# A change to a kernel

A Trainium2 kernel in raw Bass. Each change is traced through the code before it is run; then its result is given, and at the end why.

## The inputs

From the reference program:

~~~python
D_MODEL = 1024
BATCH = 1
SEQ = 512
DEPTH = 2
HEAD_DIM = 64
N_GROUP_HEADS = 4
GROUP_WIDTH = N_GROUP_HEADS * HEAD_DIM
N_MIXERS = 4
MIX_WIDTH = N_MIXERS * GROUP_WIDTH
ROPE_THETA = 500000.0
ROPE_FRACTION = 4
RMS_EPS = 1e-6
MOBA_BLOCK = 256
MOBA_TOPK = 3
MOBA_Q_CHUNK = 16
RWKV_DECAY_LORA = 64
RWKV_A_LORA = 64
RWKV_GATE_LORA = 128
RWKV_LN_EPS = 64e-5
RWKV_SPLITS = [GROUP_WIDTH, RWKV_DECAY_LORA, GROUP_WIDTH, GROUP_WIDTH, RWKV_A_LORA, RWKV_GATE_LORA]
RWKV_WIDTH = sum(RWKV_SPLITS)
SGU_CHUNK = 128
DIFF_QK_DIM = HEAD_DIM // 2
DIFF_Q_BLOCK = 128
DIFF_SUBLN_EPS = 1e-5
A_COLS = 3 * GROUP_WIDTH
B_COLS = RWKV_WIDTH
C_COLS = 2 * GROUP_WIDTH
D_COLS = 3 * GROUP_WIDTH
IN_WIDTH = A_COLS + B_COLS + C_COLS + D_COLS
N_EXPERT_GROUPS = 4
EXPERTS_PER_GROUP = 8
N_EXPERTS = N_EXPERT_GROUPS * EXPERTS_PER_GROUP
EXPERT_TOPK = 2
EXPERT_FF = D_MODEL // 2
MOE_ROW_BLOCK = 128
kernel_name = 'hybrid_moba_rwkv7_sgu_diffattn_hmoe'
~~~

The reference program's inputs, by name, type and shape:

~~~text
x: float32 [1, 512, 1024]
norm1_g: float32 [2, 1024]
w_in: float32 [2, 1024, 3072]
rwkv_mu: float32 [2, 1024]
rwkv_w0: float32 [2, 256]
rwkv_w2: float32 [2, 64, 256]
rwkv_a0: float32 [2, 256]
rwkv_a2: float32 [2, 64, 256]
rwkv_g2: float32 [2, 128, 256]
rwkv_kk: float32 [2, 256]
rwkv_ka: float32 [2, 256]
rwkv_rk: float32 [2, 4, 64]
rwkv_ln_g: float32 [2, 256]
rwkv_ln_b: float32 [2, 256]
sgu_ln_g: float32 [2, 256]
sgu_ln_b: float32 [2, 256]
sgu_w: float32 [2, 4, 128, 128]
sgu_b: float32 [2, 4, 128]
diff_lq1: float32 [2, 32]
diff_lk1: float32 [2, 32]
diff_lq2: float32 [2, 32]
diff_lk2: float32 [2, 32]
diff_subln_g: float32 [2, 64]
w_out: float32 [2, 1024, 1024]
norm2_g: float32 [2, 1024]
router_group_w: float32 [2, 1024, 4]
router_group_b: float32 [2, 4]
router_expert_w: float32 [2, 1024, 32]
router_expert_b: float32 [2, 32]
moe_w_gate: float32 [2, 32, 1024, 512]
moe_w_up: float32 [2, 32, 1024, 512]
moe_w_down: float32 [2, 32, 512, 1024]
final_g: float32 [1024]
~~~

## The kernel

This version passes the check below. Parts that the changes do not touch are left out, as marked.

~~~python
import math
from contextlib import ExitStack
import concourse.bass as bass
from concourse import mybir
import numpy as np
F32 = mybir.dt.float32
I32 = mybir.dt.int32
U8 = mybir.dt.uint8
ALU = mybir.AluOpType
ACT = mybir.ActivationFunctionType
AX = mybir.AxisListType
P = 128
SEQ, D, DEPTH = 512, 1024, 2
NT = SEQ // P
KD = D // P
HEADS, HD, GW = 4, 64, 256
NE, GROUPS, EPG, FF = 32, 4, 8, 512
KF = FF // P
CAP = 64
NOV = (2 * SEQ - NE) // CAP
ROWS = (NE + NOV) * CAP
ZB_N = 4
ZEROING = -(-(NE + NOV) // ZB_N) + -(-NOV // ZB_N)
NR = GROUPS + NE
BN = 512
NEG = -1.0e30
RMS_EPS, SUBLN_EPS, LN_EPS, RWKV_LN_EPS = 1e-6, 1e-5, 1e-5, 64e-5
LOG_DECAY = -math.exp(-0.5)
WARM = 24
UNITS_PER_STEP = [1] * 10 + [1, 0] * 3 + [0, 1] * 8 + [0] * 3
PAIRS = 2 * (SEQ // P)
LEVELS = [1, 2, 4, 8, 16, 32, 64]
def layout(fields):
    at, out = 0, {}
    for name, n in fields:
        out[name] = (at, n)
        at += n
    return out, at
CF, NCF = layout([("ident", P), ("zeros", 3 * P), ("causal", P), ("unit", 4 * P), ("head", P), ("ones", P),
                  ("cosA", NT * 8), ("sinA", NT * 8), ("cosD", NT * 4), ("sinD", NT * 4),
                  ("down4", GROUPS), ("down8", EPG), ("slot0", NE), ("hop", NE), ("blocks", NOV)])
PC, NPC = layout([("g1", KD), ("mu", 8), ("w0", 2), ("a0", 2), ("kk", 2), ("ka", 2), ("rk", 2),
                  ("lng", 2), ("lnb", 2), ("sgub", HEADS), ("g2", KD)])
PR, NPR = layout([("sgug", GW), ("sgub", GW), ("subln", HD), ("lq1", 32), ("lk1", 32), ("lq2", 32),
                  ("lk2", 32), ("lam", 1), ("oml", 1), ("rb", NR)])
def build(nc, x, w_in, w_out, pcol, prow, w2a2, g2, sguT, router, norm2_g, w_gate, w_up, w_down,
          final_g, cf, cm, out):
    ctx, of_layer = ExitStack(), ExitStack()
    with ctx:
        def sb(name, n, dt=F32):
            return ctx.enter_context(nc.sbuf_tensor(name, [P, n], dt))
        def view(t, lo, n, pat=None, **kw):
            v = t[:, lo:lo + n]
            return v.rearrange(pat, **kw) if pat else v
        sems = []
        def sem(name):
            sems.append(of_layer.enter_context(nc.semaphore(name)))
            return sems[-1]
        X = sb("X", NT * D)
        XNTb = sb("XNT", KD * SEQ)
        RING = sb("RING", 6 * 4096)
        TOK = sb("TOK", 4 * 2048)
        XSb = sb("XS", 8 * SEQ)
        SC = sb("SCAN", 4096)
# ... lines 65 to 68 left out
        OMU = sb("OMU", 8)
        OKA = sb("OKA", 2)
        RT = sb("ROUTER", KD * NR)
        SM = sb("SMALL", 300)
        IDX = sb("IDX", 8, I32)
        WT = sb("WT", 8)
        OVI = sb("OVI", NOV + 1, I32)
        PSALL = ctx.enter_context(nc.psum_tensor("banks", [P, 8 * BN], F32))
        PS = [PSALL[:, i * BN:(i + 1) * BN] for i in range(8)]
        def cst(name):
            lo, n = CF[name]
            return CFs[:, lo:lo + n]
        def pc(name, i):
            return PCs[:, PC[name][0] + i:PC[name][0] + i + 1]
        def pr(name):
            lo, n = PR[name]
            return PRs[:, lo:lo + n]
        X3 = X[:, :].rearrange("p (i d) -> p i d", i=NT)
        XNT = XNTb[:, :].rearrange("p (k t) -> p k t", k=KD)
        QKT = view(XNTb, 0, 2048, "p (j t) -> p j t", j=4)
        PB = view(XNTb, 2048, 2048, "p (b m t) -> p b m t", b=2, m=2)
        MT = view(XNTb, 0, 1024, "p (j t) -> p j t", j=2)
        SLOT = [RING[:, s * 4096:(s + 1) * 4096] for s in range(6)]
        SC0 = 3 * 4096
        XN = view(RING, SC0, 4096, "p (i d) -> p i d", i=NT)
        WORK = [view(RING, SC0 + 516 * i, 516) for i in range(7)]
        UB = view(RING, SC0, 4096, "p (u n) -> p u n", u=8)
        DB = view(RING, SC0 + 4096, 1024, "p (u n) -> p u n", u=8)
        EB = view(RING, SC0 + 5120, 1024, "p (u n) -> p u n", u=8)
        MB = view(RING, SC0 + 6144, 1024, "p (u n) -> p u n", u=8)
        FIN = [view(RING, SC0 + 6144 + 512 * i, 512) for i in range(2)]
        TT = view(RING, SC0 + 7168, 1536, "p (w m n) -> p w m n", w=3, m=4)
        ZB = view(RING, SC0 + 8704, 128)
        SA = view(RING, SC0 + 8832, 128)
        ST = view(RING, SC0 + 8960, 128)
        PT = view(RING, SC0 + 9088, 1024, "p (b t) -> p b t", b=2)
        Y = view(RING, SC0 + 10112, 1024, "p (c t) -> p c t", c=2)
        W2A2 = view(RING, SC0 + 11136, 256)
        G2 = view(RING, SC0 + 11392, 256)
        SGT = view(RING, SC0 + 11648, 512, "p (h t) -> p h t", h=HEADS)
        TK = [view(TOK, b * 2048, 2048, "p (i n) -> p i n", i=NT) for b in range(4)]
        QKV = {"A": TK[0], "D": TK[2]}
        BLOCK_TO = [TK[0], TK[1], TK[3], TK[2]]
        VAD, UV = TK[1], TK[3]
        OT = view(TOK, 0, 2048, "p (j t) -> p j t", j=4)
        PB2 = view(TOK, 2 * 2048, 2048, "p (b m t) -> p b m t", b=2, m=2)
        SUBSQ, SUBRS = TK[3][:, 0:2, GW:], TK[3][:, 2:4, GW:]
        zeros_then_causal = CFs[:, CF["zeros"][0]:CF["zeros"][0] + SEQ]
        def pbuf(m, n, h, a):
            if m == "A":
                return PB[:, n % 2, h, :]
            return (PB, PB2)[n % 2][:, h, a, :]
        XS = XSb[:, :].rearrange("p (g t) -> p g t", g=8)
        AR = view(SC, 0, 2048, "p (c m w t) -> p c m w t", c=2, m=4, w=2)
        BT = view(SC, 2048, 1024, "p (c t) -> p c t", c=2)
        KT = view(SC, 3072, 1024, "p (c t) -> p c t", c=2)
# ... lines 125 to 127 left out
        XR, ZT = view(TOK, 0, 1024), view(TOK, 4096, 1024)
        XT = view(TOK, 6144, KD * P, "p (k s) -> p k s", k=KD)
        HS = view(XSb, 0, 256)
        HID = view(XSb, 256, 256)
        HT = view(XSb, 512, 256, "p (j s) -> p j s", j=2)
        YS = [view(XSb, 1280 + b * 512, 512) for b in range(2)]
        YG = [view(TOK, n * 1024, 1024) for n in range(8)]
        RW = view(XSb, 3328, 768)
        PICKS = view(XSb, 1024, (NT + 2) * NE)
        small_at = [0]
        def small(n):
            lo = small_at[0]
            small_at[0] += n
            assert small_at[0] <= 300
            return SM[:, lo:lo + n]
# ... lines 143 to 148 left out
        xslots = nc.dram_tensor("x_slots", (ROWS, D), F32).ap()
        yslots = nc.dram_tensor("y_slots", (ROWS, D), F32).ap()
        xs_e = xslots.rearrange("(e s) d -> e s d", s=CAP)
        ys_e = yslots.rearrange("(e s) d -> e s d", s=CAP)
        def y_rows(e):
            return ys_e[bass.ds(e, 1)].rearrange("a s (n d) -> (a n) s d", n=2)
# ... lines 155 to 158 left out
        const_in = ctx.enter_context(nc.semaphore("const_in"))
        x_in = ctx.enter_context(nc.semaphore("x_in"))
        first_norm = ctx.enter_context(nc.semaphore("first_norm"))
        slots_zeroed = ctx.enter_context(nc.semaphore("slots_zeroed"))
        zero_tile = ctx.enter_context(nc.semaphore("zero_tile"))
        masks_made = ctx.enter_context(nc.semaphore("masks_made"))
        scattered = ctx.enter_context(nc.semaphore("scattered"))
        y2_stored = [ctx.enter_context(nc.semaphore(f"y2_stored{h}")) for h in range(2)]
        gathered = [ctx.enter_context(nc.semaphore(f"gathered{n}")) for n in range(8)]
        with nc.Block() as block:
            @block.sync
            def _(sp):
                sp.dma_start(X3, x.rearrange("b (i p) d -> p (b i) d", p=P)).then_inc(x_in, 16)
                sp.dma_start(CFs[:, :], cf).then_inc(const_in, 16)
                sp.dma_start(SLOT[5][:, 0:14 * P], cm).then_inc(const_in, 16)
                sp.wait_ge(const_in, 32)
            @block.vector
            def _(dve):
                dve.wait_ge(const_in, 32)
                nc.vector.tensor_copy(CMs[:, :], SLOT[5][:, 0:14 * P]).then_inc(masks_made, 1)
                dve.wait_ge(first_norm, 4)
                nc.vector.tensor_scalar(rs1, ss1, 1.0 / D, RMS_EPS, ALU.mult, ALU.add).then_inc(first_norm, 1)
                dve.wait_ge(first_norm, 6)
                nc.vector.reciprocal(rs1, rs1).then_inc(first_norm, 1)
            @block.scalar
            def _(act):
                act.wait_ge(x_in, 16)
                for i in range(NT):
                    nc.scalar.activation(XNTb[:, i * D:(i + 1) * D], X3[:, i, :], ACT.Square,
                                         accum_out=ss1[:, i:i + 1]).then_inc(first_norm, 1)
                act.wait_ge(first_norm, 5)
                nc.scalar.activation(rs1, rs1, ACT.Sqrt).then_inc(first_norm, 1)
            @block.gpsimd
            def _(pool):
                nc.gpsimd.memset(ZT, 0.0).then_inc(zero_tile, 1)
# ... lines 194 to 229 left out
        PROJ = ([("b", g) for g in range(8)] + [("t", (0, 0))] + [("l", n) for n in range(6)]
                + [("n", c) for c in range(2)] + [("t", (0, i)) for i in range(1, NT)]
                + [("t", (b, i)) for b in range(1, 4) for i in range(NT)])
        LATE = PROJ.index(("t", (1, 1)))
# ... lines 234 to 252 left out
        def run_mixers(**do):
            for kind, args in mixer_steps():
                if kind in do:
                    do[kind](*args)
        def copied(*group):
            return PROJ.index(group) - 7
        BLOCK_USED = [4, 8] + [PROJ.index(("t", (b, NT - 1))) + 1 for b in range(4)]
        def mixed(k):
            if k in (2, 3):
                return Y[:, k - 2, :]
            if k in (4, 5):
                return MT[:, k - 4, :]
            return OT[:, k if k < 2 else k - 4, :]
        with nc.Fori(0, DEPTH) as layer:
            with nc.Block() as block:
# ... lines 268 to 286 left out
                    def load(e, h, waits):
                        for m, v in enumerate((wg_v, wu_v, wd_v)):
                            s = (2 + 3 * h + m) % 6
                            sp.wait_ge(*waits[m])
                            src = v[bass.ds(layer * NE + e, 1)]
                            if m < 2:
                                sp.dma_start(SLOT[s], src.rearrange("a p n -> p (a n)")).then_inc(slot_full[s], 16)
                            else:
                                sp.dma_start(SLOT[s].rearrange("p (k d) -> p k d", k=KF),
                                             src.rearrange("a p k d -> p (a k) d")).then_inc(slot_full[s], 16)
# ... lines 297 to 299 left out
                    def load_rows(c):
                        sp.dma_start(XR, xs_2[bass.ds(c, 1)].rearrange("a s d -> s (a d)")).then_inc(rows_full, 16)
                    sp.wait_ge(rows_sent, 1)
                    load_rows(0)
                    with sp.Fori(1, NE // 2) as i:
                        sp.wait_ge(xt_ps, i)
                        load_rows(i)
                        for h in range(2):
                            e = 2 * i + h
                            load(e, h, [(gate_ps, e - 1), (up_ps, e - 1), (y2_ps, e - 1)])
                    sp.wait_ge(routed, 3)
                    nov = sp.value_load(OVI[0:1, NOV:NOV + 1], min_val=0, max_val=NOV)
                    sp.wait_ge(xt_ps, NE // 2)
                    sp.wait_ge(y2_ps, NE - 1)
                    sp.sem_inc(ov_free, 1)
                    with sp.If(nov > 0):
                        with sp.Fori(0, nov) as j:
                            e = sp.value_load(OVI[0:1, bass.ds(j, 1)], min_val=0, max_val=NE - 1)
                            w = layer * NE + e
                            sp.wait_ge(ov_free, j + 1)
                            sp.dma_start(XR[0:CAP, :], xs_e[bass.ds(j + NE, 1)].rearrange("a s d -> s (a d)")).then_inc(ov_rows, 16)
                            sp.dma_start(SLOT[2], wg_v[bass.ds(w, 1)].rearrange("a p n -> p (a n)")).then_inc(ov_in, 16)
                            sp.dma_start(SLOT[3], wu_v[bass.ds(w, 1)].rearrange("a p n -> p (a n)")).then_inc(ov_in, 16)
                            sp.dma_start(SLOT[4].rearrange("p (k d) -> p k d", k=KF),
                                         wd_v[bass.ds(w, 1)].rearrange("a p k d -> p (a k) d")).then_inc(ov_in, 16)
                            sp.wait_ge(ov_out, j + 1)
                            sp.dma_start(y_rows(j + NE), YS[0]).then_inc(ov_st, 16)
                            sp.wait_ge(ov_st, 16 * (j + 1))
                            sp.sem_inc(ov_free, 1)
                    sp.sem_inc(ov_end, 1)
                @block.tensor
                def _(pe):
                    mm, tr = nc.tensor.matmul, nc.tensor.transpose
                    ident = cst("ident")
                    for i in range(NT):
                        pe.wait_ge(n1_scaled, i + 1)
                        for k in range(KD):
                            last = tr(PS[k][:, i * P:(i + 1) * P], XN[:, i, k * P:(k + 1) * P], ident)
                            if i == NT - 1:
                                last.then_inc(n1_turned, 1)
                    def project(g):
                        kind, a = PROJ[g]
                        bank = PS[bank_of[g]]
                        before = [q for q in range(g) if bank_of[q] == bank_of[g]]
                        if before:
                            if before[-1] < 8:
                                pe.wait_ge(xs_mixed, before[-1] + 1)
                            else:
                                pe.wait_ge(proj_copied, before[-1] - 7)
                        if kind == "b":
                            n, j = g // 4, g % 4
                            if j == 0:
                                pe.wait_ge(slot_full[n], 16)
                            w = SLOT[n].rearrange("p (k n) -> p k n", k=KD)
                            for k in range(KD):
                                if g == 0:
                                    pe.wait_ge((n1_copied_a, n1_copied_v)[k % 2], k // 2 + 1)
                                last = mm(bank[:, :], w[:, k, j * P:(j + 1) * P], XNT[:, k, :], start=(k == 0), stop=(k == KD - 1))
                            last.then_inc(proj_ps, 1)
                        elif kind == "t":
                            b, i = a
                            n = b + 2
                            if i == 0:
                                pe.wait_ge(slot_full[n % 3], 16 * (n // 3 + 1))
                            w = SLOT[n % 3].rearrange("p (k n) -> p k n", k=KD)
                            for k in range(KD):
                                last = mm(bank[:, :], XNT[:, k, i * P:(i + 1) * P], w[:, k, :], start=(k == 0), stop=(k == KD - 1))
                            last.then_inc(proj_ps, 1)
                        elif kind == "n":
                            pe.wait_ge(kk_sq, a + 1)
                            mm(bank[:, :], cst("head"), WORK[5 + a][:, 0:SEQ], start=True, stop=True).then_inc(proj_ps, 1)
                        else:
                            w, c = divmod(a, 2)
                            cols = slice(c * P, (c + 1) * P)
                            if a == 0:
                                pe.wait_ge(params_in, 80)
                                pe.wait_ge(lora_in, 1)
                                pe.wait_ge(xs_mixed, 8)
                            if w == 0:
                                last = mm(bank[:, :], W2A2[0:64, cols], XS[0:64, 0, :], start=True, stop=True)
                            elif w == 1:
                                last = mm(bank[:, :], W2A2[64:128, cols], XS[64:128, 0, :], start=True, stop=True)
                            else:
                                pe.wait_ge(lora_in, 2)
                                last = mm(bank[:, :], G2[:, cols], XS[:, 5, :], start=True, stop=True)
                            last.then_inc(proj_ps, 1)
                    for g in range(LATE):
                        project(g)
                    def mix_positions():
                        pe.wait_ge(sgu_v, 1)
                        pe.wait_ge(sgu_w, 1)
                        for i in range(NT):
                            for h in range(HEADS):
                                last = mm(PS[6 + i // 2][:, (i % 2) * GW + h * HD:(i % 2) * GW + (h + 1) * HD],
                                          SGT[:, h, :], UV[:, i, GW + h * HD:GW + (h + 1) * HD], start=True, stop=True)
                        last.then_inc(sgu_ps, 1)
                    def rwkv(c, m, step):
                        s = mix[m]
                        head = lambda t, j: t[j * HD:(j + 1) * HD]
                        v = lambda ch, j: TT[:, 2, ch, j * HD:(j + 1) * HD]
                        hc = lambda j: slice(j * HD, (j + 1) * HD)
                        if step[0] == "P":
                            pe.wait_ge(scan_in, c + 1)
                            if c == 0:
                                pe.wait_ge(proj_copied, LATE - 8)
                            if c:
                                pe.wait_ge(mix["A"]["fin_in"], 4)
                            for u in range(2 * step[1], 2 * step[1] + 2):
                                ch, j = divmod(u, 2)
                                if u >= 2:
                                    pe.wait_ge(s["prod_masked"], u - 1)
                                bank, t = PS[1 + u % 2], slice(ch * P, (ch + 1) * P)
                                ar = head(AR[:, c, ch, :, :], j).rearrange("p w t -> p (w t)")
                                mm(bank[:, 0:256], head(BT[:, c, t], j), ar, start=True, stop=True)
                                mm(bank[:, 256:512], head(KT[:, c, t], j), ar, start=True, stop=True).then_inc(s["prod_ps"], 1)
                            for j in range(2 if step[1] == 3 else 0):
                                for ch in range(4):
                                    last = mm(PS[3 + j][:, ch * P:(ch + 1) * P], head(AR[:, c, ch, 0, :], j),
                                              head(BT[:, c, ch * P:(ch + 1) * P], j), start=True, stop=True)
                                last.then_inc(s["prod_ps"], 1)
                        elif step == "T":
                            pe.wait_ge(s["prod_masked"], 10)
                            for w, src in enumerate((BT[:, c, :], KT[:, c, :], XS[:, 3 + c, :])):
                                for ch in range(4):
                                    last = tr(PS[1 + w][:, ch * P:(ch + 1) * P], src[:, ch * P:(ch + 1) * P], ident)
                                last.then_inc(s["turn_ps"], 1)
                        elif step[0] == "L":
                            n = step[1]
                            for q in range(2):
                                if n == 1:
                                    pe.wait_ge(s["turned"], 3)
                                    pe.wait_ge(s["eye"], 6)
                                else:
                                    pe.wait_ge(s["de_merged"], 4 * (n - 2) + 2 * q + 2)
                                for w in range(4):
                                    u = 4 * q + w
                                    last = mm(PS[1 + q][:, w * P:(w + 1) * P], UB[:, u, 0:P], DB[:, u, :], start=True, stop=True)
                                last.then_inc(s["m1_ps"], 1)
                            for q in range(2):
                                pe.wait_ge(s["m1_copied"], 2 * (n - 1) + q + 1)
                                for side in range(2):
                                    if n == 6 and side == 0:
                                        continue
                                    if n == 6:
                                        pe.wait_ge(s["de_merged"], 20 + q)
                                    elif n > 1 or q > 0:
                                        pe.wait_ge(s["de_merged"], 4 * (n - 1) + 2 * q + side - 1)
                                    for w in range(4):
                                        u = 4 * q + w
                                        if side == 0:
                                            last = mm(PS[3][:, w * P:(w + 1) * P], EB[:, u, :], MB[:, u, :], start=True, stop=True)
                                        else:
                                            last = mm(PS[4][:, w * P:(w + 1) * P], MB[:, u, :], EB[:, u, :], start=True, stop=True)
                                    last.then_inc(s["de_ps"], 1)
                        elif step[0] == "Z":
                            ch = step[1]
                            if ch == 0:
                                pe.wait_ge(s["de_merged"], 22)
                            else:
                                pe.wait_ge(s["s_done"], ch)
                            for j in range(2):
                                last = mm(PS[1][:, hc(j)], UB[:, 2 * ch + j, 256:384], v(ch, j), start=(j == 0), stop=(ch == 0 and j == 1))
                            if ch:
                                last = mm(PS[1][:, 0:P], AR[:, c, ch, 0, :], ST, start=False, stop=True)
                            last.then_inc(s["z_ps"], 1)
                        elif step[0] == "B":
                            ch = step[1]
                            pe.wait_ge(s["z_copied"], ch + 1)
                            for j in range(2):
                                last = mm(PS[2][:, hc(j)], EB[:, 2 * ch + j, :], ZB[:, hc(j)], start=True, stop=True)
                            last.then_inc(s["sa_ps"], 1)
                        elif step[0] == "S":
                            ch = step[1]
                            pe.wait_ge(s["sa_copied"], ch + 1)
                            if ch < 3:
                                mm(PS[4][:, 0:P], TT[:, 0, ch, :], SA, start=True, stop=False)
                                last = mm(PS[4][:, 0:P], TT[:, 1, ch, :], TT[:, 2, ch, :], start=False, stop=True)
                                last.then_inc(s["s_ps"], 1)
                            if ch:
                                pe.wait_ge(s["y_copied"], ch)
                            for j in range(2):
                                u, o = 2 * ch + j, PS[3][j * HD:(j + 1) * HD, 0:P]
                                mm(o, SA[:, hc(j)], UB[:, u, 128:256], start=True, stop=False)
                                last = mm(o, v(ch, j), UB[:, u, 384:512], start=False, stop=(ch == 0))
                            if ch:
                                last = mm(PS[3][:, 0:P], ST, AR[:, c, ch, 1, :], start=False, stop=True)
                            last.then_inc(s["y_ps"], 1)
                        elif step == "F":
                            pe.wait_ge(s["y_copied"], 4)
                            mm(PS[1][:, :], cst("head"), Y[:, c, :], start=True, stop=True).then_inc(s["fin_ps"], 1)
                            pe.wait_ge(s["fin_in"], 1)
                            mm(PS[2][:, :], cst("head"), FIN[0], start=True, stop=True).then_inc(s["fin_ps"], 1)
                            pe.wait_ge(s["fin_sq"], 1)
                            mm(PS[3][:, :], cst("head"), FIN[1], start=True, stop=True).then_inc(s["fin_ps"], 1)
                    def attn(m, u):
                        s, nm = mix[m], 2 if m == "D" else 1
                        if u == 0:
                            pe.wait_ge(roped[m], 2)
                            pe.wait_ge(sgu_done, 1)
                            pe.wait_ge(proj_copied, len(PROJ) - 8)
                            for j in range(4):
                                if j >= 2:
                                    pe.wait_ge(s["qk_copied"], j - 1)
                                for i in range(NT):
                                    last = tr(PS[5 + j % 2][:, i * P:(i + 1) * P], QKV[m][:, i, j * P:(j + 1) * P], ident)
                                last.then_inc(s["qk_ps"], 1)
                            pe.wait_ge(s["qk_copied"], 4)
                        if 2 <= u < PAIRS + 2:
                            n = u - 2
                            hp, i = divmod(n, NT)
                            pe.wait_ge(s["pt_copied"], 2 * n + 2)
                            if n == NT:
                                pe.wait_ge(s["o_done"], 1)
                            elif n == 0 and m == "D":
                                pe.wait_ge(mix["A"]["o_done"], 2)
                            for b in range(i + 1):
                                for h in range(2):
                                    v0 = (0 if m == "A" else GW) + (2 * hp + h) * HD
                                    last = mm(PS[0][h * HD:(h + 1) * HD, i * P:(i + 1) * P], VAD[:, b, v0:v0 + HD],
                                              PT[:, h, b * P:(b + 1) * P], start=(b == 0), stop=(b == i))
                            last.then_inc(s["o_ps"], 1)
                        def turn_probs(n, h):
                            pe.wait_ge(s["probs"], 2 * n + h + 1)
                            if n or h:
                                pe.wait_ge(s["pt_copied"], 2 * n + h)
                            elif m == "D":
                                pe.wait_ge(mix["A"]["pt_copied"], 2 * PAIRS)
                            for b in range(n % NT + 1):
                                last = tr(PS[7][:, b * P:(b + 1) * P], pbuf(m, n, h, nm - 1)[:, b * P:(b + 1) * P], ident)
                            last.then_inc(s["pt_ps"], 1)
                        def scores(n, a):
                            hp, i = divmod(n, NT)
                            w = (i + 1) * P
                            if n or a:
                                pe.wait_ge(s["maxed"], 2 * (nm * n + a))
                            for h in range(2):
                                rows = slice(h * 64 + a * 32, h * 64 + a * 32 + 64 // nm)
                                mm(PS[5 + h][:, 0:w], QKT[rows, hp, i * P:w], QKT[rows, 2 + hp, 0:w],
                                   start=True, stop=True).then_inc(s["scores"], 1)
                        if 1 <= u <= PAIRS:
                            turn_probs(u - 1, 0)
                        if u < PAIRS:
                            scores(u, 0)
                        if 1 <= u <= PAIRS:
                            turn_probs(u - 1, 1)
                        if u < PAIRS and m == "D":
                            scores(u, 1)
                        if m == "D" and u in (PAIRS, PAIRS + 1):
                            j = u - PAIRS
                            pe.wait_ge(sub_sq, j + 1)
                            pe.wait_ge(s["maxed"], 4 * PAIRS)
                            mm(PS[5 + j].rearrange("p (a n) -> p a n", a=2), cst("head"), SUBSQ, start=True, stop=True).then_inc(sub_ps, 1)
                        if m == "D" and u == PAIRS + 2:
                            pe.wait_ge(s["pt_copied"], 2 * PAIRS)
                            pe.wait_ge(s["o_done"], 2)
                            for t in range(2):
                                for i in range(NT):
                                    last = tr(PS[(7, 0)[t]][:, i * P:(i + 1) * P], UV[:, i, t * P:(t + 1) * P], ident)
                                last.then_inc(mt_ps, 1)
                    run_mixers(proj=project, rwkv=rwkv, attn=attn, sgu_out=mix_positions)
                    def turn_x(i):
                        pe.wait_ge(res_added, 5 + i)
                        if i >= 2:
                            pe.wait_ge(n2_copied_a, i - 1)
                            pe.wait_ge(n2_copied_v, i - 1)
                        for k in range(KD):
                            last = tr(PS[2 * (i % 2) + k // 4][:, (k % 4) * P:(k % 4 + 1) * P], X3[:, i, k * P:(k + 1) * P], ident)
                        last.then_inc(n2_turned, 1)
                    def route_logits(i):
                        rw = RT[:, :].rearrange("p (k n) -> p k n", k=KD)
                        pe.wait_ge(n2_copied_a, i + 1)
                        pe.wait_ge(n2_copied_v, i + 1)
                        pe.wait_ge(rt_scaled, 1)
                        for k in range(KD):
                            last = mm(PS[4][:, i * NR:(i + 1) * NR], X2T[:, i, k, :], rw[:, k, :], start=(k == 0), stop=(k == KD - 1))
                        last.then_inc(logits, 1)
                    for n, ks in ((0, (0, 1, 4, 5)), (0, (2, 3, 6, 7)), (1, range(KD))):
                        if n == 0 and ks[0] == 0:
                            pe.wait_ge(mt_a, 2)
                            pe.wait_ge(mix["D"]["fin_in"], 4)
                        elif n == 0:
                            pe.wait_ge(mix["D"]["y_done"], 1)
                            pe.wait_ge(sub_done, 2)
# ... lines 583 to 598 left out
                    for b in range(NT):
                        lo = b + 1 if b else 0
                        mm(PS[2][:, lo * NE:(NT + 1) * NE], cst("ones"), PICKS[:, (lo - b) * NE:(NT + 1 - b) * NE], start=(b == 0), stop=False)
                    mm(PS[2][:, 0:(NT + 1) * NE], before_me, PICKS[:, NE:], start=False, stop=True).then_inc(ranks, 1)
                    for n in range(WARM):
                        mm(PS[5][:, :], ident, XNT[:, n % KD, :], start=True, stop=True)
                    def turn_rows(n, done):
                        rows = XR[0:n, :].rearrange("s (p k) -> s p k", k=KD)
                        for k in range(KD):
                            last = tr(PS[k // 4][:, (k % 4) * P:(k % 4) * P + n], rows[:, :, k], ident[0:n, 0:n])
                        last.then_inc(done, 1)
                    def gate_or_up(w, bank, h):
                        w = w.rearrange("p (k n) -> p k n", k=KD)
                        for k in range(KD):
                            for f in range(2):
                                last = mm(bank[f * CAP:(f + 1) * CAP, 0:256], XT[:, k, h * CAP:(h + 1) * CAP], w[:, k, f * 256:(f + 1) * 256],
                                          start=(k == 0), stop=(k == KD - 1))
                        return last
                    def turn_hidden(done):
                        for j in range(2):
                            last = tr(PS[4][:, j * P:(j + 1) * P], HID[:, j * P:(j + 1) * P], ident)
                        last.then_inc(done, 1)
                    def down(w):
                        w = w.rearrange("p (k d) -> p k d", k=KF)
                        for k in range(KF):
                            f, j = divmod(k, 2)
                            for n in range(2):
                                last = mm(PS[5][n * CAP:(n + 1) * CAP, :], HT[:, j, f * CAP:(f + 1) * CAP], w[:, k, n * BN:(n + 1) * BN],
                                          start=(k == 0), stop=(k == KF - 1))
                        return last
                    full0 = (3, 3, 2, 0, 0, 0)
                    def weights(m, i, h):
                        slot = (2 + 3 * h + m) % 6
                        pe.wait_ge(slot_full[slot], 16 * (i + full0[slot] + 1))
                        return SLOT[slot]
# ... lines 634 to 654 left out
                    expert(NE // 2 - 1, 0)
                    expert(NE // 2 - 1, 1, last=True)
                    nov = pe.value_load(OVI[0:1, NOV:NOV + 1], min_val=0, max_val=NOV)
                    with pe.If(nov > 0):
# ... lines 659 to 676 left out
                    def root(t):
                        roots[0] += 1
                        act.wait_ge(root_in, roots[0])
                        ac(t, t, ACT.Sqrt).then_inc(root_out, 1)
# ... lines 681 to 722 left out
                    def decays(c):
                        act.wait_ge(cs_ready, c + 1)
                        if c:
                            act.wait_ge(scan_in, 1)
                        ac(WORK[4], WORK[0], ACT.Exp).then_inc(exps_ready, 1)
                        ac(WORK[2], WORK[0], ACT.Exp, scale=-1.0).then_inc(exps_ready, 1)
# ... lines 729 to 734 left out
                    def gelus():
                        act.wait_ge(lam_in, 1)
                        ac(lamt[:, 0:2], lamt[:, 0:2], ACT.Exp).then_inc(lam_in, 1)
                        act.wait_ge(proj_copied, copied("t", (2, NT - 1)))
                        for t in range(2):
                            ac(UV[:, 2 * t:2 * t + 2, :], UV[:, 2 * t:2 * t + 2, :], ACT.Gelu).then_inc(gelu_done, 1)
                        root(srs)
                    def rwkv(c, m, step):
                        s = mix[m]
                        if step == "T":
                            for w in range(3):
                                act.wait_ge(s["turn_ps"], w + 1)
                                ac(TT[:, w, :, :].rearrange("p m n -> p (m n)"), PS[1 + w][:, :], ACT.Copy).then_inc(s["turned"], 1)
                        elif step[0] == "L":
                            for q in range(2):
                                act.wait_ge(s["m1_ps"], 2 * (step[1] - 1) + q + 1)
                                if step[1] == 1 and c:
                                    act.wait_ge(mix["A"]["y_done"], 1)
                                if step[1] > 1:
                                    act.wait_ge(s["de_ps"], 4 * (step[1] - 2) + 2 * q + 2)
                                ac(MB[:, 4 * q:4 * q + 4, :].rearrange("p u n -> p (u n)"), PS[1 + q][:, :], ACT.Copy).then_inc(s["m1_copied"], 1)
                        elif step[0] == "Z":
                            ch = step[1]
                            act.wait_ge(s["z_ps"], ch + 1)
                            ac(ZB, PS[1][:, 0:P], ACT.Copy).then_inc(s["z_copied"], 1)
                        elif step[0] == "S":
                            ch = step[1]
                            act.wait_ge(s["y_ps"], ch + 1)
                            act.wait_ge(roped["A"], 2)
                            ac(Y[:, c, ch * P:(ch + 1) * P], PS[3][:, 0:P], ACT.Copy).then_inc(s["y_copied"], 1)
                        elif step == "F":
                            act.wait_ge(s["fin_in"], 2)
                            ac(FIN[1], Y[:, c, :], ACT.Square).then_inc(s["fin_sq"], 1)
                            root(FIN[1])
# ... lines 769 to 809 left out
                    def copy_x(i):
                        act.wait_ge(n2_turned, i + 1)
                        ac(X2T[:, i, 0:4, :].rearrange("p k t -> p (k t)"), PS[2 * (i % 2)][:, :], ACT.Copy).then_inc(n2_copied_a, 1)
# ... lines 813 to 838 left out
                def _(dve):
                    V = nc.vector
                    count, roots = [0], [0]
                    def link(ins):
                        count[0] += 1
                        ins.then_inc(vec, 1)
                        dve.wait_ge(vec, count[0])
                    def root(out, ss, scale, eps):
                        V.tensor_scalar(out, ss, scale, eps, ALU.mult, ALU.add).then_inc(root_in, 1)
                        roots[0] += 1
                        dve.wait_ge(root_out, roots[0])
                    def rstd(out, ss, scale, eps):
                        root(out, ss, scale, eps)
                        link(V.reciprocal(out, out))
# ... lines 853 to 863 left out
                    on_diag = ST.rearrange("p (a n) -> p a n", a=2)
                    link(V.tensor_tensor(on_diag, cst("ident").rearrange("p (a n) -> p a n", a=2),
                                         pr("subln")[:, None, :].to_broadcast([P, 2, HD]), ALU.mult))
                    link(V.tensor_reduce(slno, ST, AX.X, ALU.add))
# ... lines 868 to 922 left out
                    def gate_u():
                        dve.wait_ge(sgu_ps, 1)
                        for h in range(HEADS):
                            for t in range(2):
                                ps = PS[6 + t][:, :].rearrange("p (i n) -> p i n", i=2)[:, :, h * HD:(h + 1) * HD]
                                u = UV[:, 2 * t:2 * t + 2, h * HD:(h + 1) * HD]
                                link(V.scalar_tensor_tensor(u, ps, pc("sgub", h), u, ALU.add, ALU.mult))
                        dve.sem_inc(sgu_done, 1)
# ... lines 931 to 944 left out
                    def rwkv(c, m, step):
                        s = mix[m]
                        mask = lambda n, up: CMs[:, (7 * up + n) * P:(7 * up + n + 1) * P][:, None, :].to_broadcast([P, 4, P])
                        if step[0] == "P":
                            for u in range(2 * step[1], 2 * step[1] + 2):
                                dve.wait_ge(s["prod_ps"], u + 1)
                                V.tensor_tensor(UB[:, u, :], PS[1 + u % 2][:, :], cst("unit"), ALU.mult).then_inc(s["prod_masked"], 1)
                            if c:
                                for part in ((0,), (1,), (2,), (3, 4))[step[1]]:
                                    finish(0, "A", part)
                            if step[1] < 3:
                                return
                            dve.wait_ge(s["eye"], 2)
                            for j in range(2):
                                dve.wait_ge(s["prod_ps"], 9 + j)
                                V.copy_predicated(DB[:, j::2, :], mask(0, 0), PS[3 + j][:, :].rearrange("p (u n) -> p u n", u=4)).then_inc(s["prod_masked"], 1)
                            dve.wait_ge(s["prod_masked"], 10)
                            for q in range(2):
                                V.copy_predicated(EB[:, 4 * q:4 * q + 4, :], mask(0, 1), UB[:, 4 * q:4 * q + 4, 0:P]).then_inc(s["eye"], 2)
                        elif step[0] == "L":
                            n = step[1]
                            for q in range(2):
                                for side in range(2):
                                    if n == 6 and side == 0:
                                        continue
                                    done = 4 * (n - 1) + 2 * q + side + 1 if n < 6 else 21 + q
                                    dve.wait_ge(s["de_ps"], done)
                                    dst = (DB, EB)[side][:, 4 * q:4 * q + 4, :]
                                    V.copy_predicated(dst, mask(n, side), PS[3 + side][:, :].rearrange("p (u n) -> p u n", u=4)).then_inc(s["de_merged"], 1)
                        elif step[0] == "B":
                            ch = step[1]
                            dve.wait_ge(s["sa_ps"], ch + 1)
                            V.tensor_copy(SA, PS[2][:, 0:P]).then_inc(s["sa_copied"], 1)
                        elif step[0] == "S":
                            ch = step[1]
                            if ch < 3:
                                dve.wait_ge(s["s_ps"], ch + 1)
                                cc = carry[:, 4 * c + ch:4 * c + ch + 1]
                                dve.wait_ge(s["y_ps"], ch + 1)
                                t = PS[4][:, 0:P]
                                if ch:
                                    link(V.tensor_tensor(ST, t, ST, ALU.add))
                                    t = ST
                                V.scalar_tensor_tensor(ST, t, cc, cst("head"), ALU.mult, ALU.mult).then_inc(s["s_done"], 1)
                        elif step == "F":
                            y, r, k, v = Y[:, c, :], XS[:, 6 + c, :], XS[:, 1 + c, :], XS[:, 3 + c, :]
                            dve.wait_ge(s["de_ps"], 22)
                            dve.wait_ge(s["y_ps"], 4)
                            link(V.tensor_tensor(FIN[0], r, k, ALU.mult))
                            V.tensor_scalar(FIN[0], FIN[0], pc("rk", c), None, ALU.mult).then_inc(s["fin_in"], 1)
                            dve.wait_ge(s["fin_ps"], 1)
                            V.scalar_tensor_tensor(y, PS[1][:, :], -1.0 / HD, y, ALU.mult, ALU.add).then_inc(s["fin_in"], 1)
                            dve.wait_ge(s["fin_ps"], 2)
                            V.tensor_tensor(FIN[0], PS[2][:, :], v, ALU.mult).then_inc(s["fin_in"], 1)
                            dve.wait_ge(s["fin_ps"], 3)
                            root(FIN[1], PS[3][:, :], 1.0 / HD, RWKV_LN_EPS)
                            dve.sem_inc(s["fin_in"], 1)
                        elif step == "G":
                            for part in range(5):
                                finish(c, m, part)
                    def attn(m, u):
# ... lines 1006 to 1023 left out
                        if u < PAIRS:
# ... lines 1025 to 1029 left out
                            for a in range(nm):
                                for h in range(2):
                                    n = 2 * (nm * u + a) + h
                                    dve.wait_ge(s["scores"], n + 1)
                                    V.tensor_tensor_reduce(pbuf(m, u, h, a)[:, 0:w], PS[5 + h][:, 0:w], zeros_then_causal[:, SEQ - w:],
                                                           -1.0, -NEG, ALU.add, ALU.min, nmx[:, base + n:base + n + 1]).then_inc(s["maxed"], 1)
                        if u in (NT + 1, PAIRS + 1):
# ... lines 1037 to 1049 left out
                    def copy_x(i):
                        dve.wait_ge(n2_turned, i + 1)
                        V.tensor_copy(X2T[:, i, 4:8, :].rearrange("p k t -> p (k t)"), PS[2 * (i % 2) + 1][:, :]).then_inc(n2_copied_v, 1)
                    def scale_x(i):
                        V.scalar_tensor_tensor(XN2[:, i, :], X3[:, i, :], rs2[:, i:i + 1], G2ROW, ALU.mult, ALU.mult).then_inc(n2_scaled, 1)
# ... lines 1055 to 1074 left out
                    L = rv(0, NT * NR).rearrange("p (i n) -> p i n", i=NT)
# ... lines 1076 to 1078 left out
                    def first_max(vals, n, down, top, hot):
                        t3 = top[:, :, None]
                        wide = [P, NT, n]
                        link(V.tensor_reduce(top, vals, AX.X, ALU.max))
                        link(V.tensor_tensor(hot, vals, t3.to_broadcast(wide), ALU.is_equal))
                        link(V.tensor_tensor(hot, hot, down[:, None, :].to_broadcast(wide), ALU.mult))
                        link(V.tensor_reduce(rv(760, 4), hot, AX.X, ALU.max))
                        link(V.tensor_tensor(hot, hot, rv(760, 4)[:, :, None].to_broadcast(wide), ALU.is_equal))
# ... lines 1087 to 1144 left out
                    def copy_rows(n, done):
                        V.tensor_copy(XT[:, :, 0:n], PSALL[:, 0:2 * BN].rearrange("p (k s) -> p k s", k=KD)[:, :, 0:n]).then_inc(done, 1)
                    def hide(done):
                        V.tensor_tensor(HID, HS, PS[3][:, 0:256], ALU.mult).then_inc(done, 1)
                    def copy_hidden(done):
                        V.tensor_copy(HT.rearrange("p j s -> p (j s)"), PS[4][:, 0:256]).then_inc(done, 1)
# ... lines 1151 to 1167 left out
                    for h in range(2):
                        expert(0, h, first=True)
                    with dve.Fori(1, NE // 2 - 1) as i:
                        for h in range(2):
                            expert(i, h)
                    expert(NE // 2 - 1, 0)
                    expert(NE // 2 - 1, 1, last=True)
                    nov = dve.value_load(OVI[0:1, NOV:NOV + 1], min_val=0, max_val=NOV)
                    with dve.If(nov > 0):
# ... lines 1177 to 1197 left out
                def _(pool):
                    G = nc.gpsimd
                    done = [0]
                    def link(ins):
                        done[0] += 1
                        ins.then_inc(gp, 1)
                        pool.wait_ge(gp, done[0])
                    def rope(m, scratch, heads, half):
                        t = QKV[m].rearrange("p i (g n) -> p i g n", g=heads)
                        a1, a2 = t[:, :, :, 0:half], t[:, :, :, half:2 * half]
                        shp = [P, NT, heads, half]
                        cos, sin = (cst(f + m).rearrange("p (i n) -> p i n", i=NT)[:, :, None, :].to_broadcast(shp) for f in ("cos", "sin"))
                        w = [view(RING, scratch + q * 256, 256, "p (i g n) -> p i g n", i=NT, g=heads) for q in range(4)]
                        G.tensor_tensor(w[0], a1, cos, ALU.mult)
                        G.tensor_tensor(w[1], a2, sin, ALU.mult)
                        G.tensor_tensor(w[2], a2, cos, ALU.mult)
                        link(G.tensor_tensor(w[3], a1, sin, ALU.mult))
                        G.tensor_tensor(a1, w[0], w[1], ALU.subtract).then_inc(roped[m], 1)
                        G.tensor_tensor(a2, w[2], w[3], ALU.add).then_inc(roped[m], 1)
                    pool.wait_ge(proj_copied, copied("t", (0, NT - 1)))
                    rope("A", SC0 + 10112, 8, 8)
                    eye = cst("ident")[:, None, :].to_broadcast([P, 8, P])
                    for buf in (DB, EB):
                        G.tensor_copy(buf, eye).then_inc(mix["A"]["eye"], 1)
# ... lines 1222 to 1252 left out
        fin_in, fin_done, fin_out = (ctx.enter_context(nc.semaphore(n)) for n in ("fin_g", "fin_done", "fin_out"))
        OUTB = view(TOK, 0, 4096, "p (i d) -> p i d", i=NT)
        with nc.Block() as block:
            @block.sync
            def _(sp):
                sp.dma_start(G2ROW, final_g.rearrange("(a n) -> a n", a=1).to_broadcast([P, D])).then_inc(fin_in, 16)
                for i in range(NT):
                    sp.wait_ge(fin_done, i + 1)
                    sp.dma_start(out[0, i * P:(i + 1) * P, :], OUTB[:, i, :]).then_inc(fin_out, 16)
                sp.wait_ge(fin_out, 16 * NT)
            @block.vector
            def _(dve):
                dve.wait_ge(fin_in, 16)
                for i in range(NT):
                    nc.vector.scalar_tensor_tensor(OUTB[:, i, :], X3[:, i, :], rs1[:, i:i + 1], G2ROW, ALU.mult, ALU.mult).then_inc(fin_done, 1)
def constants():
    t = np.arange(P)
    cf = np.zeros((P, NCF), np.float32)
    def put(name, a):
        lo, n = CF[name]
        cf[:, lo:lo + n] = a
    before, upto = t[:, None] < t[None, :], t[:, None] <= t[None, :]
    put("ident", np.eye(P))
    put("causal", np.where(t[None, :] <= t[:, None], 0.0, NEG))
    put("unit", np.concatenate([before, upto, before, upto], 1))
# ... lines 1278 to 1296 left out
def kernel(x, norm1_g, w_in, rwkv_mu, rwkv_w0, rwkv_w2, rwkv_a0, rwkv_a2, rwkv_g2, rwkv_kk, rwkv_ka, rwkv_rk,
# ... lines 1298 to 1302 left out
    L = DEPTH
# ... lines 1304 to 1312 left out
    def slots(w, cols):
        parts = [np.asarray(w)[:, :, c].reshape(L, KD, P, len(c)).transpose(0, 2, 1, 3).reshape(L, P, -1) for c in cols]
        return np.ascontiguousarray(np.stack(parts, 1))
    def per_channel(a, n):
        return np.asarray(a).reshape(L, n, P).transpose(0, 2, 1)
# ... lines 1318 to 1337 left out
    args = [nc.dram_tensor(f"in_{k}", a.shape, mybir.dt.from_np(a.dtype), kind="ExternalInput").ap() for k, a in arrays.items()]
    out = nc.dram_tensor("out_dram", (1, SEQ, D), F32, kind="ExternalOutput").ap()
# ... lines 1340 to 1343 left out
~~~

## The check

Each version is built for the chip and then run in the instruction-level simulator with its race detector on. The run must end, and the outputs must be finite and agree with the reference within bounds. A version can fail by a data race, a semaphore race, a deadlock, NaN or inf, wrong values, a read of memory that it has not written, or a refusal by the build. The simulator fills memory that was never written with NaN and refuses most reads of bytes that still belong to an earlier tile.

## Change 1, to the kernel above

~~~diff
--- before.py
+++ after.py
@@ -393,6 +393,8 @@
                                 last = mm(PS[6 + i // 2][:, (i % 2) * GW + h * HD:(i % 2) * GW + (h + 1) * HD],
                                           SGT[:, h, :], UV[:, i, GW + h * HD:GW + (h + 1) * HD], start=True, stop=True)
                         last.then_inc(sgu_ps, 1)
+                    def keep_busy():
+                        mm(PS[4][:, P:4 * P], ident, zeros_then_causal[:, 0:3 * P], start=True, stop=True)
                     def rwkv(c, m, step):
                         s = mix[m]
                         head = lambda t, j: t[j * HD:(j + 1) * HD]
@@ -462,12 +464,16 @@
                             if ch:
                                 last = mm(PS[1][:, 0:P], AR[:, c, ch, 0, :], ST, start=False, stop=True)
                             last.then_inc(s["z_ps"], 1)
+                            if c:
+                                keep_busy()
                         elif step[0] == "B":
                             ch = step[1]
                             pe.wait_ge(s["z_copied"], ch + 1)
                             for j in range(2):
                                 last = mm(PS[2][:, hc(j)], EB[:, 2 * ch + j, :], ZB[:, hc(j)], start=True, stop=True)
                             last.then_inc(s["sa_ps"], 1)
+                            if c:
+                                keep_busy()
                         elif step[0] == "S":
                             ch = step[1]
                             pe.wait_ge(s["sa_copied"], ch + 1)
@@ -484,6 +490,8 @@
                             if ch:
                                 last = mm(PS[3][:, 0:P], ST, AR[:, c, ch, 1, :], start=False, stop=True)
                             last.then_inc(s["y_ps"], 1)
+                            if c:
+                                keep_busy()
                         elif step == "F":
                             pe.wait_ge(s["y_copied"], 4)
                             mm(PS[1][:, :], cst("head"), Y[:, c, :], start=True, stop=True).then_inc(s["fin_ps"], 1)
~~~

### Trace

1. Hunk by hunk.
 - Hunk 1 adds `keep_busy()`: one matmul into `PS[4][:, P:4 * P]`, columns 128 to 511 of bank 4, all 128 partitions. It reads `ident` and `zeros_then_causal[:, 0:3 * P]`, with `start=True, stop=True` and no increment.
 - Hunk 2 calls it for `c` = 1 after the `z_ps` increment in Z and after the `sa_ps` increment in B.
 - Hunk 3 calls it for `c` = 1 after the `y_ps` increment in S.

2. Are the operands legal and written? `zeros_then_causal` starts at `CF["zeros"][0]` and is 512 wide. Its first 384 columns are exactly the `zeros` field, `3 * P`. `put` fills an array made by `np.zeros`, and `sp.wait_ge(const_in, 32)` in the first block covers the load. The stationary operand is 128x128 and the moving one 128x384. The output is 1536 bytes at byte offset 512, ending at 2048, inside one bank. The product is finite zero. This closes on `("zeros", 3 * P)`.

3. Does `start=True` destroy an accumulation? The Trainium skill's PSUM page says that such a matmul clears the written bits of the whole bank on the quadrants written, not the data. The bank 4 group in S is two adjacent matmuls, `start=True, stop=False` then `start=False, stop=True`, with no call between them. Z's group is in `PS[1]`, B's in `PS[2]`, the y groups in `PS[3]`. Each later bank 4 group opens with `start=True` again. No sum is lost.

4. Can the Z call meet a reader of bank 4? For `ch` = 0, PE has passed `pe.wait_ge(s["de_merged"], 22)`, so the DVE `copy_predicated` reads of `PS[3 + side]`, bank 4 for side 1, are finished. For `ch` = 1, `pe.wait_ge(s["s_done"], 1)` follows the DVE read of `PS[4][:, 0:P]` from S 0. For `ch` = 3 the value is 3 and the same holds. Closed by `s_done`.

5. Can the B call? It follows Z of the same `ch` on PE and then `pe.wait_ge(s["z_copied"], ch + 1)`. DVE's next scan read of bank 4 needs `s_ps` = `ch + 1`, which PE raises only in the following S step. The matmuls of S come later in PE order, and matmuls complete in program order by the TensorE page. The B filler is therefore complete before `s_ps` rises.

6. The S call, `c` = 1, `ch` = 0. PE waits `sa_copied` 1, writes `PS[4][:, 0:P]` and raises `s_ps` to 1. It then writes y into `PS[3]` and raises `y_ps` to 1. `keep_busy()` comes next, with no wait: it writes bank 4, columns 128 to 511.
 DVE waits `s_ps` 1, then `dve.wait_ge(s["y_ps"], ch + 1)`, which is 1. It then runs `V.scalar_tensor_tensor(ST, t, cc, ...)` with `t = PS[4][:, 0:P]`. The increment that releases this read is the one directly in front of the filler.

7. Does anything order the filler against that read? PE's next wait on DVE in the scan is `s_done` 1, in Z of `ch` = 1, after the filler. The filler raises no semaphore, and DVE waits on nothing later than `y_ps` 1. Neither side waits for the other.

8. Do disjoint columns save it? The bytes differ: columns 0 to 127 read, 128 to 511 written. The PSUM page says that a TensorE write and a VectorE read of the same bank and quadrant collide even at disjoint columns, and that access must be guarded by bank and quadrant. Both accesses cover all four quadrants of bank 4, so this is an unordered bank conflict.

9. Middle and last trips. At `ch` = 1 DVE first does `link(V.tensor_tensor(ST, t, ST, ALU.add))`, reading `PS[4][:, 0:P]` after `y_ps` 2, beside the second S filler. `ch` = 2 repeats this with `y_ps` 3. At `ch` = 3, `if ch < 3` skips the bank 4 read, so that filler meets no scan reader.

10. Other users of bank 4. F writes banks 1, 2 and 3, and the printed attention lines use 0, 5, 6 and 7. All projections are waited for at `u == 0` of attn. `mixer_steps` is left out, so the exact interleaving is not visible, but PE's adjacent filler and DVE's two waits sit inside their own steps. The filler adds no wait and no increment, so no deadlock or semaphore race arises. Its zeros lie outside the columns that the scan reads.

11. Weighing. Operands, accumulation, and the Z and B calls close. The S call stays open for `ch` = 0, 1 and 2: TensorE writes bank 4 just when `y_ps` releases DVE to read it. The forecast is a PSUM bank conflict, first at S 0 of `c` = 1. The remaining doubt is whether the detector judges by bank or by bytes; the check names bank conflicts among the data races.

Verdict before the run: it fails with a data race (chance of passing: 25 in 100).

### Result

The version failed with a data race.

~~~text
PsumBankConflict: PSUM bank conflict (core 0): DVE READ(banks) and the earlier PE WRITE(banks) both use PSUM bank 4, partitions 0-31, and nothing orders them: the earlier instruction is PE instruction #846 and engine DVE is only synchronized with PE instructions through #845.
Prior Instruction I-1455 :  PE Matmult out=[dt.float32@banks_set+2176:[[4096, 128], [1, 384]]] in=[dt.float32@CF_set+128:[[1595, 128], [1, 384]], dt.float32@CF_set:[[1595, 128], [1, 128]]] start_tensor_calc=True stop_tensor_calc=True tile_size=(128, 128) tile_position=(0, 0) 
Current Instruction I-3231 : DVE TensorScalarPtr wait:S[y_psD]>=1 out=[dt.float32@RING_set+21248:[[24576, 128], [1, 128]]] in=[dt.float32@banks_set+2048:[[4096, 128], [1, 128]], dt.float32@SMALL_set+36:[[300, 128], [1, 1]], dt.float32@CF_set+1152:[[1595, 128], [1, 128]]] op0=AluOpType.mult reverse0=False op1=AluOpType.mult reverse1=False apply_transpose=False is_tensor_scalar_addr=False is_scalar_tensor_tensor=True is_tensor_tensor_scan=False negate_second_output=False  update:S[s_doneD]++1
~~~

## Trying a fix

Steps 6 and 7 found this fault. Bank 4 spans `banks` columns 2048 to 2559; PE #846 (I-1455) writes from 2176 and DVE I-3231 reads from 2048. `y_psD` reaches only #845. The filler in S needs a bank whose last reader PE has awaited: bank 2, through `sa_copied`.

~~~diff
--- before.py
+++ after.py
@@ -394,6 +394,6 @@
                                           SGT[:, h, :], UV[:, i, GW + h * HD:GW + (h + 1) * HD], start=True, stop=True)
                         last.then_inc(sgu_ps, 1)
-                    def keep_busy():
-                        mm(PS[4][:, P:4 * P], ident, zeros_then_causal[:, 0:3 * P], start=True, stop=True)
+                    def keep_busy(bank=4):
+                        mm(PS[bank][:, P:4 * P], ident, zeros_then_causal[:, 0:3 * P], start=True, stop=True)
                     def rwkv(c, m, step):
                         s = mix[m]
@@ -492,5 +492,5 @@
                             last.then_inc(s["y_ps"], 1)
                             if c:
-                                keep_busy()
+                                keep_busy(2)
                         elif step == "F":
                             pe.wait_ge(s["y_copied"], 4)
~~~

At the S filler, PE has passed `sa_copied` at `ch + 1`, so DVE's copy from bank 2 is over. The next scan read there waits for `sa_ps`, or for `fin_ps` 2 in F, each raised by a later matmul. Both open with `start=True`. The Z and B fillers stay in bank 4, ordered by `s_done`, `de_merged` and `s_ps`. No wait or count changes. The small risk is a left-out reader of bank 2 interleaved with this scan. Chance of passing: 92 in 100.

The patched version passed the check.

The run confirms that with the S filler in bank 2 the conflict is gone and the check passes; the patched version was not run on a chip. The patch cures the fault and adds no wait. It gives up nothing of the change: all three calls stay in place, and only the bank of the S filler differs. Another place to mend is inside S, with the filler in bank 4 ahead of the matmuls that raise `y_ps`; that form was not run.

## Why change 1 failed

The deciding rule comes from the Trainium skill's PSUM page: two engines must be ordered by bank and quadrant, not by address. Before the change, PE's last write to the bank in an S step was the one that raised `s_ps`, and its next one had to wait for `s_done`.

A chip would be harmed if the two accesses overlap in time: that page reports `PSUM_COLLISION` for such a pair, with colliding reads mostly returning wrong data.

The trace in hindsight. The forecast was right. Steps 6 to 8 decided it.

One statement is false: step 11 says that the check names bank conflicts among the data races, but the printed check does not mention PSUM banks. The verdict did not depend on that clause.

The doubt left in step 11, whether the detector judges by bank or by bytes, is settled: it reports a conflict on PSUM bank 4 although the columns do not overlap. The word `banks` in the message is only the tensor's name. The conflicts that step 9 traces for `ch` = 1 and 2 follow from the same lines, but no message shows them: the failing run reported the first, and the patched version moves the filler for every `ch`. Step 10's remark on interleaving touched the left-out `mixer_steps`; the finding did not rest on it.

To carry over. When an unsignalled filler matmul is added after a semaphore increment, check which engine that increment releases and whether it reads or writes the filler's PSUM bank in the same quadrants, even in other columns. A bank is free of this conflict if PE has already waited for the other engines' accesses to it and their next access needs an increment on a later PE matmul or transpose. The filler must also overwrite no value still needed and, with `start=True`, must not fall inside an open accumulation group of that bank and quadrant.
